# A change to a kernel

A Trainium2 kernel in Tile. Each change is traced through the code before it is run; then its result is given, and at the end why.

## The inputs

From the reference program:

~~~python
D_MODEL = 1024
BATCH = 1
SEQ = 256
DEPTH = 2
CHUNK = 64
HEAD_DIM = 64
N_SELF_HEADS = 12
N_DIFF_HEADS = 6
N_MEM_HEADS = 4
N_MEM = 256
SELF_WIDTH = N_SELF_HEADS * HEAD_DIM
MEM_WIDTH = N_MEM_HEADS * HEAD_DIM
IN_WIDTH = 3 * SELF_WIDTH + MEM_WIDTH
LEFT_CHUNKS = 8
BAND = (LEFT_CHUNKS + 1) * CHUNK
REL_CLIP = 128
N_REL = 2 * REL_CLIP + 1
Q_BLOCK = 128
D_FF = 2816
ROPE_THETA = 10000.0
EPS = 1e-6
NEG_INF = -1e30
N_MIXERS = 2
N_A_LAYERS = (DEPTH + 1) // 2
N_B_LAYERS = DEPTH // 2
kernel_name = 'hybrid_chunked_diff_memory_macaron'
_drawn_inputs = setup_inputs
def setup_inputs(seed: int = 0) -> dict:
    key = jax.random.key(seed)
    ks = iter(jax.random.split(key, 40))
    f32 = jnp.float32
    def nrm(shape, scale):
        return jax.random.normal(next(ks), shape, f32) * scale
    def gain(shape):
        return 1.0 + 0.02 * jax.random.normal(next(ks), shape, f32)
    x = nrm((BATCH, SEQ, D_MODEL), 1.0)
    mem = nrm((BATCH, N_MEM, D_MODEL), 1.0)
    offset = jax.random.randint(next(ks), (BATCH, 1), 0, SEQ, dtype=jnp.int32)
    positions = offset + jnp.arange(SEQ, dtype=jnp.int32)[None, :]
    return {
        'x': x,
        'mem': mem,
        'positions': positions,
        'ffn1_norm': gain((DEPTH, D_MODEL)),
        'ffn1_w_gate': nrm((DEPTH, D_MODEL, D_FF), D_MODEL ** -0.5),
        'ffn1_w_up': nrm((DEPTH, D_MODEL, D_FF), D_MODEL ** -0.5),
        'ffn1_w_down': nrm((DEPTH, D_FF, D_MODEL), D_FF ** -0.5),
        'mix_norm': gain((DEPTH, D_MODEL)),
        'mem_norm': gain((DEPTH, D_MODEL)),
        'w_in': nrm((DEPTH, D_MODEL, IN_WIDTH), D_MODEL ** -0.5),
        'w_mem_kv': nrm((DEPTH, D_MODEL, 2 * MEM_WIDTH), D_MODEL ** -0.5),
        'mem_q_norm': gain((DEPTH, HEAD_DIM)),
        'mem_k_norm': gain((DEPTH, HEAD_DIM)),
        'w_out': nrm((DEPTH, SELF_WIDTH + MEM_WIDTH, D_MODEL), (SELF_WIDTH + MEM_WIDTH) ** -0.5),
        'a_q_norm': gain((N_A_LAYERS, HEAD_DIM)),
        'a_k_norm': gain((N_A_LAYERS, HEAD_DIM)),
        'a_rel_bias': nrm((N_A_LAYERS, N_SELF_HEADS, N_REL), 0.1),
        'b_q_norm': gain((N_B_LAYERS, HEAD_DIM)),
        'b_k_norm': gain((N_B_LAYERS, HEAD_DIM)),
        'b_lambda_q1': nrm((N_B_LAYERS, HEAD_DIM), 0.1),
        'b_lambda_k1': nrm((N_B_LAYERS, HEAD_DIM), 0.1),
        'b_lambda_q2': nrm((N_B_LAYERS, HEAD_DIM), 0.1),
        'b_lambda_k2': nrm((N_B_LAYERS, HEAD_DIM), 0.1),
        'b_subln': gain((N_B_LAYERS, 2 * HEAD_DIM)),
        'ffn2_norm': gain((DEPTH, D_MODEL)),
        'ffn2_w_gate': nrm((DEPTH, D_MODEL, D_FF), D_MODEL ** -0.5),
        'ffn2_w_up': nrm((DEPTH, D_MODEL, D_FF), D_MODEL ** -0.5),
        'ffn2_w_down': nrm((DEPTH, D_FF, D_MODEL), D_FF ** -0.5),
    }
def setup_inputs(seed=0):
    import zlib
    import numpy as np
    out = dict(_drawn_inputs(seed))
    spreads = {}
    factors = {'ffn1_norm': 4.12,
     'mix_norm': 3.276,
     'mem_norm': 8.0,
     'mem_q_norm': 8.0,
     'mem_k_norm': 8.0,
     'a_q_norm': 8.0,
     'a_k_norm': 8.0,
     'a_rel_bias': 3.644,
     'b_q_norm': 6.294,
     'b_k_norm': 6.079,
     'b_lambda_q1': 4.823,
     'b_lambda_k1': 7.11,
     'b_lambda_q2': 3.791,
     'b_lambda_k2': 6.536,
     'b_subln': 131.037,
     'ffn2_norm': 4.786}
    for name, (base, spread) in spreads.items():
        noise = np.random.default_rng([zlib.crc32(name.encode()), seed]).standard_normal(out[name].shape)
        drawn = base * np.exp(spread * noise) if base else spread * noise
        out[name] = __import__('jax').numpy.asarray(drawn.astype(out[name].dtype))
    for name, factor in factors.items():
        out[name] = (out[name] * factor).astype(out[name].dtype)
    return out
~~~

## The kernel

This version passes the check below. Parts that the changes do not touch are left out, as marked.

~~~python
import math
from fractions import Fraction
from contextlib import ExitStack
import numpy as np
import concourse.bass as bass
import concourse.tile as tile
from concourse import bass_utils, mybir
from concourse.masks import make_identity
from concourse._compat import with_exitstack
F32 = mybir.dt.float32
F32R = mybir.dt.float32r
BF16 = mybir.dt.bfloat16
I32 = mybir.dt.int32
AF = mybir.ActivationFunctionType
ALU = mybir.AluOpType
AX = mybir.AxisListType
P = 128
D = 1024
SEQ = 256
DEPTH = 2
HD = 64
FF = 2816
NG = FF // 256
KT = D // P
EPS = 1e-6
NEG = -1e30
BIG = 3.0e38
MAGIC = 12582912.0
LAMBDA_INIT = 0.8 - 0.6 * math.exp(-0.3 * 1)
GC_FFN1, GC_MIX, GC_MEM, GC_FFN2 = 0, 16, 32, 48
GC_MQ, GC_MK, GC_AQ, GC_AK, GC_SUB = 64, 66, 68, 69, 70
NGC = 71
HOP = 0.22
T_MM = 0.216
T_TR = 0.107
SLACK = 0.4
AHEAD = 0
class Flow:
    def __init__(self):
        self.now = 0.0
        self.free = {"A": 0.0, "V": 0.0, "G": 0.0}
        self.threads = []
        self.idle = []
    def spawn(self, gen, idle=False):
        (self.idle if idle else self.threads).append([self.now, gen])
    def pe(self, dur):
        self.now += dur
        return self.now + HOP
    def eng(self, e, dur):
        self.free[e] = max(self.free[e], self.now) + dur
        return self.free[e] + HOP
    def act(self, n, extra=0.0):
        return self.eng("A", 0.15 + n / 1200.0 + extra)
    def dve(self, n, extra=0.0):
        return self.eng("V", 0.07 + n / 960.0 + extra)
    def pool(self, dur):
        return self.eng("G", dur)
    def _ready(self, th):
        w = th[0]
        return w() if callable(w) else w <= self.now
    def _resume(self, th, where):
        try:
            th[0] = next(th[1])
        except StopIteration:
            where.remove(th)
    def step(self):
        moved = False
        again = True
        while again:
            again = False
            ready = [th for th in self.threads if self._ready(th)]
            ready.sort(key=lambda th: -1.0 if callable(th[0]) else th[0])
            for th in ready:
                if self._ready(th):
                    self._resume(th, self.threads)
                    again = moved = True
            if not again:
                for th in list(self.idle):
                    if self._ready(th):
                        self._resume(th, self.idle)
                        again = moved = True
        return moved
    def _advance(self, limit=None):
        c = [th[0] for th in self.threads + self.idle if not callable(th[0])] + list(self.free.values())
        c = [t for t in c if t > self.now]
        if limit is not None:
            c.append(limit)
        assert c, "no step left to take"
        self.now = min(c)
    def until(self, cond):
        self.step()
        while not cond():
            self._advance()
            self.step()
    def at(self, t):
        self.step()
        while self.now < t:
            self._advance(t)
            self.step()
class Slots:
    def __init__(self, flow, pool, tag, n):
        self.flow, self.pool, self.tag, self.left = flow, pool, tag, n
    def has(self, n=1):
        return lambda: self.left >= n
    def take(self, shape, dt, name):
        assert self.left > 0, name
        self.left -= 1
        return self.pool.tile(shape, dt, tag=self.tag, name=name)
    def give(self, n=1):
        self.left += n
# ... lines 111 to 121 left out
):
    nc = tc.nc
    PSUM = bass.MemoryType.PSUM
    NRAW, NHL, NT2 = 3, 4, 19
    flow = Flow()
    const = ctx.enter_context(tc.tile_pool(name="const", bufs=1))
    wraw = ctx.enter_context(tc.tile_pool(name="wraw", bufs=NRAW))
    whl = ctx.enter_context(tc.tile_pool(name="whl", bufs=NHL))
    xtp = ctx.enter_context(tc.tile_pool(name="xtp", bufs=1))
    gp = ctx.enter_context(tc.tile_pool(name="gp", bufs=12))
    t2 = ctx.enter_context(tc.tile_pool(name="t2", bufs=NT2))
    sm = ctx.enter_context(tc.tile_pool(name="sm", bufs=48))
    pp = ctx.enter_context(tc.tile_pool(name="pp", bufs=8, space=PSUM))
    dram = ctx.enter_context(tc.tile_pool(name="dram", bufs=4, space=bass.MemoryType.DRAM))
    banks = Slots(flow, pp, "ps", 8)
    g4 = Slots(flow, gp, "g", 12)
    g2 = Slots(flow, t2, "t", NT2)
    ctx.enter_context(tc.manual_schedule())
    def small(shape, name):
        return sm.tile(shape, F32, tag="s", name=name)
    def bank(name, shape=(P, 4, P)):
        return banks.take(list(shape), F32, name)
    g1row = const.tile([16, P], F32, name="g1row")
    nc.scalar.dma_start(out=g1row, in_=ffn1_norm.rearrange("l (k p) -> (l k) p", p=P))
    xs = [const.tile([P, D], F32, name=f"x{tb}") for tb in range(2)]
    def load_x(tb, hf):
        nc.sync.dma_start(out=xs[tb][:, hf * 512:(hf + 1) * 512],
                          in_=x[0, tb * P:(tb + 1) * P, hf * 512:(hf + 1) * 512])
    load_x(0, 0)
    ident = const.tile([P, P], F32, name="ident")
    make_identity(nc, ident)
    nhalf = const.tile([P, 8], F32, name="nhalf")
    nc.gpsimd.memset(nhalf, -0.5)
    junk = const.tile([P, 512], BF16, name="junk")
    dummy = const.tile([P, 1], F32, name="dummy")
    nc.gpsimd.memset(dummy, 0.0)
    flip = const.tile([P, P], F32, name="flip")
# ... lines 159 to 162 left out
    def later(out_, in_):
        late_loads.append((out_, in_))
    def loaded():
        n = len(late_loads)
        yield lambda: late_done[0] >= n
        yield flow.now + 14.0
    late_done = [0]
    gcol = const.tile([P, NGC], F32, name="gcol")
    gcs = const.tile([P, 4], F32, name="gcs")
    def gain_columns():
        grow = const.tile([NGC - 16, P], F32, name="grow")
# ... lines 174 to 192 left out
        def __init__(self, parts):
            self.parts = parts
            self.raw = self.arrive = None
            self.block = [None] * 4
    class Item:
        def __init__(self, raws, uses=8, w=1):
            self.raws, self.uses = raws, uses
            self.hi = self.lo = None
            self.hit, self.lot, self.st = [None] * 7, [None] * 7, [None] * 4
            self.n, self.frees, self.takes, self.gives, self.guest = 1, 1, 0, 0, False
            self.sums, self.t = [], []
            self.index = len(items)
            w = 1 if len(items) < 2 else w
            self.units = [(self.own(q, w), q, w, None) for q in range(0, 4, w)]
            items.append(self)
        def own(self, q, w=1, i=0):
            return lambda: self.raws[i].raw[:, q * 512:(q + w) * 512]
        def part(self, lo, q, w=1):
            ts = self.lo if lo else self.hi
            if self.guest and q >= 4:
                return ts[q // 2 - 1].rearrange("p k t -> p (k t)")[:, q % 2 * 512:(q % 2 + w) * 512]
            return ts[q // 4][:, q % 4 * 512:(q % 4 + w) * 512]
# ... lines 215 to 219 left out
    LAT = 1.5
    at = [0]
    def add_raw(parts):
        chunks.append(Chunk(parts))
        return chunks[-1]
    def add_chunk(parts, uses=8, w=1):
        return Item([add_raw(parts)], uses, w)
    def loader():
        for i, c in enumerate(chunks):
            yield lambda: raw_left[0] > 0
            raw_left[0] -= 1
            c.raw = wraw.tile([P, 2048], F32, tag="raw", name=f"raw{i}")
            dma_free[0] = max(dma_free[0], flow.now)
            n = len(c.parts)
            lat = LAT if i > 1 else 0.6
            for j, (dst, src) in enumerate(c.parts):
# ... lines 236 to 246 left out
            if i == 1:
                for tb in range(2):
                    load_x(tb, 1)
                    dma_free[0] += 0.75
            if i > 4 and late_done[0] < len(late_loads):
                dst, src = late_loads[late_done[0]]
                late_done[0] += 1
                nc.sync.dma_start(out=dst, in_=src)
                dma_free[0] += 0.3
    def calm_a(i):
        return lambda: flow.free["A"] <= flow.now + SLACK or i <= at[0] + AHEAD
    def calm_v(i):
        return lambda: flow.free["V"] <= flow.now + SLACK or i <= at[0] + AHEAD
    def split_hi():
        for i, it in enumerate(items):
# ... lines 262 to 267 left out
            it.hi, it.lo = ([whl.tile([P, 2048], F32R, tag=x, name=f"{x}{i}_{j}") for j in range(it.n)]
                            for x in ("hi", "lo"))
            if it.guest:
                for x, ts in (("xh", it.hi), ("xl", it.lo)):
                    ts += [xtp.tile([P, KT, P], F32R, tag=f"{x}{j}", name=f"g{x}{j}") for j in range(2)]
# ... lines 273 to 281 left out
    def split_lo():
        for i, it in enumerate(items):
            if it.sums:
                yield lambda: all(r.raw is not None for r in it.raws) and g2.left >= it.takes + 2
                yield max(r.arrive for r in it.raws)
                it.t += [g2.take([P, 512], F32, "wsum") for _ in range(it.takes)]
# ... lines 288 to 300 left out
    def k4(t):
        return t.rearrange("p (k n) -> p k n", k=4)
    def k2(t):
        return t.rearrange("p (k n) -> p k n", k=2)
    def cols4(w, c, c0, n, o, pieces=1):
        st = 4 // pieces
        return [((lambda raw, a=a: k4(raw)[:, a:a + st, o:o + n]),
                 w[c * 512 + a * P:c * 512 + (a + st) * P, c0:c0 + n].rearrange("(k p) n -> p k n", p=P))
                for a in range(0, 4, st)]
    def rows2(w, r):
        return [(lambda raw: k2(raw), w[r * 256:(r + 1) * 256, :].rearrange("(k p) n -> p k n", p=P))]
    SEVEN = {(0, 1): (), (0, 2): (1, 4, 7), (1, 1): (1, 4, 7), (1, 2): (1, 3, 5, 7)}
    PAIR = {(0, 1): 4, (0, 2): 3, (1, 1): 3, (1, 2): 3}
    def turned2(w, r):
        src = w[r * 256:(r + 1) * 256, :].rearrange("(k b i) n -> b i k n", k=2, b=4)
        return [((lambda raw, b=b: k2(raw)[b::4]), src[b]) for b in range(4)]
    plan = {}
    WI = (((0, 256), (768, 256)), ((1536, 512),),
          ((256, 256), (1024, 256)), ((512, 256), (1280, 256)), ((2048, 256), (2304, 256)))
    WO = (0, 1, 2, 3)
    def seven_item(it, guest):
        r = [it.own(q) for q in range(4)]
        t = lambda j: lambda: it.t[j]
        it.n, it.uses, it.takes, it.gives, it.guest = 1 if guest else 2, 7, 4, 4, guest
        it.sums = [(r[1], r[0]), (r[3], t(0)), (r[3], r[1]), (r[2], t(1))]
        it.units = [(r[0], 0, 1, None), (r[2], 1, 1, None), (r[3], 2, 1, None)] + [(t(j), 3 + j, 1, j) for j in range(4)]
    def pair_items(raws):
        r11, r12, r22, r21 = raws
        def sums(need, x, y, held=None):
            it = Item(need, 4)
            it.t, it.takes = (held.t, 0) if held else ([], 4)
            at_ = lambda v, j: it.own(j, 1, v) if isinstance(v, int) else (lambda: v.t[j])
            it.sums = [(at_(x, j), at_(y, j)) for j in range(4)]
            it.units = [((lambda j=j: it.t[j]), j, 1, j) for j in range(4)]
            return it
        def plain(r, frees):
            it = Item([r], 4, 2)
            it.frees = frees
            return it
        made = {}
        def m1():
            made["b11"] = plain(r11, 0)
        def m5():
            made["t1"] = sums([r12, r11], 0, 1)
        def m7():
            made["t3"] = sums([r22, r12], 0, 1)
            made["t3"].gives = 4
        def m6():
            made["t2"] = sums([r22], 0, made["t1"], made["t1"])
            made["t2"].frees = 0
        def m3():
            made["b22"] = plain(r22, 1)
        def m2():
            made["b21"] = plain(r21, 0)
        def m4():
            made["t4"] = sums([r21], 0, made["t2"], made["t2"])
            made["t4"].gives = 4
        return made, dict(m1=m1, m5=m5, m7=m7, m6=m6, m3=m3, m2=m2, m4=m4)
    def plan_ffn(l, nm, wg, wu, wd):
        def parts(g, c):
            pieces = (4, 2)[len(chunks)] if len(chunks) < 2 else 1
            a = cols4(wg[l], c, g * 256, 256, 0, pieces)
            b = cols4(wu[l], c, g * 256, 256, 256, pieces)
            return [q for ab in zip(a, b) for q in ab]
        gu = {}
        pair = PAIR[l, nm]
        work = [(g, c) for g in range(NG) for c in range(2)]
        if (l, nm) == (0, 1):
            work[:4] = [(g, c) for c in range(2) for g in range(2)]
        if pair is not None:
# ... lines 371 to 375 left out
            for x in ("11", "m1", "p", "12", "m5", "p", "22", "m7", "p", "m6", "p", "m3", "p", "p", "21", "m2", "p", "m4"):
                work.append(next(p) if x == "p" else x)
            work += list(p)
            blocks = {"11": (pair, 0), "12": (pair + 1, 0), "22": (pair + 1, 1), "21": (pair, 1)}
# ... lines 380 to 382 left out
        for w in work:
            if w in ("11", "12", "22", "21"):
                chunks.append(which[w])
            elif isinstance(w, str):
                mk[w]()
# ... lines 388 to 393 left out
        dn = []
        for c in range(NG):
            dn.append(add_chunk(turned2(wd[l], c)))
            if c in SEVEN[l, nm]:
                seven_item(dn[-1], c != SEVEN[l, nm][0])
            elif c >= NG - 3:
                u = dn[-1].units
                u[1], u[2] = u[2], u[1]
        plan[l, nm, "dn"] = dn
    for l in range(DEPTH):
# ... lines 404 to 408 left out
        for blk in WI:
            ids = []
            for c in range(2):
                o, parts = 0, []
                for c0, n in blk:
                    parts += cols4(w_in[l], c, c0, n, o)
                    o += n
                ids.append(add_chunk(parts))
            plan[l, "in"].append(ids)
        plan[l, "out"] = [add_chunk(rows2(w_out[l], r)) for r in WO]
        plan_ffn(l, 2, ffn2_w_gate, ffn2_w_up, ffn2_w_down)
# ... lines 420 to 437 left out
    def turn(dst, src, flipped=False):
        nc.tensor.transpose(out=dst, in_=src, identity=flip if flipped else ident)
        return flow.pe(T_TR)
    def rsqrt(dst, ss, n, scale):
        v = small([P, 8], "v")
        nc.vector.tensor_scalar(out=v[:, :n], in0=ss, scalar1=scale, scalar2=EPS, op0=ALU.mult, op1=ALU.add)
        yield flow.dve(n)
        nc.gpsimd.tensor_tensor(out=dst, in0=v[:, :n], in1=nhalf[:, :n], op=ALU.pow)
        yield flow.pool(0.3 + 0.165 * n)
    class Xt:
        def __init__(self, keep=False):
            self.h = [xtp.tile([P, KT, P], F32R, tag=f"xh{tb}", name=f"xh{tb}") for tb in range(2)]
            self.l = [xtp.tile([P, KT, P], F32R, tag=f"xl{tb}", name=f"xl{tb}") for tb in range(2)]
            self.ss = [sm.tile([P, 2], F32, tag="xss", name="xss", bufs=4) for _ in range(2)]
            self.r = [sm.tile([P, 1], F32, tag="xr", name="xr", bufs=4) for _ in range(2)]
            self.t = [[None] * KT for _ in range(2)]
            self.rt = [None, None]
            self.done = [0, 0]
            self.keep, self.y, self.ft = keep, {}, [None] * 4
    def prep_half(xt, tb, hf, gc, wait=0.0):
        yield banks.has()
        tp = bank("xtp")
        for k in range(4):
            t = turn(tp[:, k, :], xs[tb][:, hf * 512 + k * P:hf * 512 + (k + 1) * P])
        yield t
        yield g2.has()
        y = g2.take([P, 4, P], F32, "y")
        ks = slice(hf * 4, hf * 4 + 4)
        g = gcol[:, gc + hf * 4:gc + hf * 4 + 4]
        nc.vector.tensor_tensor(out=y, in0=tp, in1=g.unsqueeze(2).broadcast_to([P, 4, P]), op=ALU.mult)
        banks.give()
        yield flow.dve(512)
        nc.scalar.copy(out=xt.h[tb][:, ks, :], in_=y)
        yield flow.act(512)
        nc.vector.tensor_sub(xt.l[tb][:, ks, :], y, xt.h[tb].bitcast(F32)[:, ks, :])
        if xt.keep:
            xt.y[tb, hf] = y
        else:
            g2.give()
        t = flow.dve(512)
        for k in range(hf * 4, hf * 4 + 4):
            xt.t[tb][k] = t
        flow.spawn(square(xt, tb, hf, flow.now + wait))
    def square(xt, tb, hf, t):
        yield t
        nc.scalar.activation(junk, xs[tb][:, hf * 512:(hf + 1) * 512], AF.Square,
                             accum_out=xt.ss[tb][:, hf:hf + 1])
        yield flow.act(512, 0.1)
        xt.done[tb] += 1
        if xt.done[tb] == 2:
            yield from prep_rstd(xt, tb)
    def prep_rstd(xt, tb):
        s = small([P, 1], "sst")
        nc.vector.tensor_add(s, xt.ss[tb][:, 0:1], xt.ss[tb][:, 1:2])
        flow.dve(1, 0.15)
        yield from rsqrt(xt.r[tb], s, 1, 1.0 / D)
        xt.rt[tb] = flow.now
    class Acc:
        def __init__(self):
            self.ps = [[bank(f"acc{tb}{hf}", (P, 512)) for hf in range(2)] for tb in range(2)]
            self.t = [[None, None], [None, None]]
    def finish(acc, tb, xt, gc, half):
        for hf in range(2):
            sl = slice(hf * 512, (hf + 1) * 512)
            yield lambda: acc.t[tb][hf] is not None
            yield acc.t[tb][hf]
            if xt is None and tb == hf == 1:
                for q, queue in enumerate((nc.sync, nc.scalar)):
                    part = slice(512 + 256 * q, 768 + 256 * q)
                    nc.vector.scalar_tensor_tensor(out=xs[1][:, part], in0=acc.ps[1][1][:, 256 * q:256 * q + 256],
                                                   scalar=0.5, in1=xs[1][:, part], op0=ALU.mult, op1=ALU.add)
                    queue.dma_start(out=out[0, P:2 * P, part], in_=xs[1][:, part])
                return
            if half:
                nc.vector.scalar_tensor_tensor(out=xs[tb][:, sl], in0=acc.ps[tb][hf], scalar=0.5, in1=xs[tb][:, sl],
                                               op0=ALU.mult, op1=ALU.add)
            else:
                nc.vector.tensor_add(xs[tb][:, sl], acc.ps[tb][hf], xs[tb][:, sl])
            banks.give()
            yield flow.dve(512)
            if xt is None:
                nc.sync.dma_start(out=out[0, tb * P:(tb + 1) * P, sl], in_=xs[tb][:, sl])
            else:
                yield from prep_half(xt, tb, hf, gc)
    def ffn(l, nm, xt, gc_next):
        hts = [None] * NG
        htt = [None] * NG
        sv = SEVEN[l, nm]
        prog = [-1]
        def evac(g, ps, end, gives=None):
            hb = None
            for tb in range(2):
                yield lambda: end[tb] is not None and xt.rt[tb] is not None
                yield end[tb]
                yield g2.has(3)
                sil = g2.take([P, 256], F32, "sil")
                nc.scalar.activation(sil, ps[tb][:, 0:256], AF.Silu, scale=xt.r[tb])
                yield flow.act(256)
                h = g2.take([P, 256], F32, "h")
                nc.vector.scalar_tensor_tensor(out=h, in0=ps[tb][:, 256:512], scalar=xt.r[tb], in1=sil,
                                               op0=ALU.mult, op1=ALU.mult)
                t = flow.dve(256, 0.06)
                g2.give()
                (gives or (banks, banks))[tb].give()
                if hb is None:
                    hb = g2.take([P, 4, 2, 2, 32], F32, "hb")
                yield t
                nc.vector.transpose(out=hb[:, :, tb].rearrange("p b f j -> p f b j"),
                                    in_=h.rearrange("p (f b i) -> p f b i", f=2, b=4))
                t = flow.dve(256, 0.05)
                g2.give()
            yield t
            hd = dram.tile([4, 32, 4, P], F32, tag="hd", name="hd")
            nc.sync.dma_start(out=hd.rearrange("a i b x -> (a i) (b x)"), in_=hb.rearrange("p b t f j -> p (b t f j)"))
            yield flow.now + 3.0
            g2.give()
            yield flow.now + 2.0
            yield g2.has()
            hr = g2.take([P, 4, P], F32, "hr")
            nc.sync.dma_start(out=hr, in_=hd.rearrange("a i b x -> (i b) a x"))
            yield flow.now + 6.5
            src = hr.rearrange("p a (c j) -> p c a j", c=4)
            if g in sv:
                yield from seven_forms(g, src)
                return
            yield g4.has()
            ht = g4.take([P, 2, 4, P], F32R, "ht")
            hi, lo = (ht[:, i].rearrange("p c (a j) -> p c a j", a=4) for i in range(2))
            nc.scalar.copy(out=hi, in_=src)
            yield flow.act(512)
            nc.vector.tensor_sub(lo, src, hi.bitcast(F32))
            t = flow.dve(512)
            g2.give()
            hts[g], htt[g] = ht, t
        def seven_forms(g, src):
            yield lambda: g4.left >= 2 and g2.left >= 4 and (sv.index(g) < 2 or prog[0] >= sv[1])
            ht = [g4.take([P, 8, P], F32R, "h7") for _ in range(2)]
            sf = g2.take([P, 4, P], F32, "sf")
# ... lines 576 to 586 left out
            for js, x, hi, lo in parts:
                nc.scalar.copy(out=hi, in_=x)
                ts.append(flow.act(P * (js.stop - js.start)))
            for (js, x, hi, lo), t in zip(parts, ts):
                yield t
# ... lines 592 to 595 left out
        def seven(c, ms):
            flow.until(lambda: hts[c] is not None)
            ht, first, last = hts[c], c == sv[0], c == sv[-1]
            for q, j, m in ((0, 0, 0), (1, 1, None), (2, 6, None), (3, 3, 1), (4, 4, 2), (5, 5, 3), (6, 2, None)):
                ps = ms[m] if m is not None else acc.ps[q // 6][q // 2 % 2 if q < 6 else 0]
                t = dense(ps, ht[0][:, j], ht[1][:, j], lambda: htt[c], dn[c], q,
                          first and m is not None, last and m is not None)
            g4.give(2)
            return t
        def seven_sums(ms, t):
            def into_x(tb, hf, v):
                sl = slice(hf * 512, (hf + 1) * 512)
                nc.vector.scalar_tensor_tensor(out=xs[tb][:, sl], in0=v, scalar=0.5, in1=xs[tb][:, sl],
                                               op0=ALU.mult, op1=ALU.add)
                flow.dve(512)
            def plus(o, v, m):
                nc.vector.tensor_add(o, v, m)
                return flow.dve(512)
# ... lines 614 to 639 left out
        def plain_chunk(g, c, tbs, ks=range(4)):
            if g not in open_:
                flow.until(banks.has(2))
                open_[g] = [bank(f"gu{tb}", (P, 512)) for tb in range(2)], [None, None]
                flow.spawn(evac(g, *open_[g]))
            ps, end = open_[g]
            for tb in tbs:
# ... lines 647 to 657 left out
        def pair_forms():
            yield lambda: len(xt.y) == 4 and g4.left >= 4 and ((l, nm) != (0, 1) or at[0] >= 5)
            y = xt.y
            fm = [g4.take([P, 2, 4, P], F32R, "xf") for _ in range(4)]
# ... lines 662 to 678 left out
            def plus(o, x, m):
                nc.vector.tensor_add(o, x, m)
                return flow.dve(512)
# ... lines 682 to 706 left out
        def product(m):
            name, left = {"m1": ("b11", (0, 0)), "m5": ("t1", 0), "m7": ("t3", 2), "m6": ("t2", 1), "m3": ("b22", 3),
                          "m2": ("b21", (0, 1)), "m4": ("t4", (1, 1))}[m]
            flow.until(banks.has())
            pb[m] = bank("pair_" + m, (P, 512))
            if m == "m1":
                flow.spawn(pair_sums())
                for e in range(2):
                    flow.spawn(evac(pair + e, pps[e], pend[e], (g2, g2)))
            for k in range(4):
                if isinstance(left, int):
                    flow.until(lambda: xt.ft[left] is not None)
                    f = xt.fm[left]
                    fh, fl, ready = f[:, 0, k, :], f[:, 1, k, :], lambda: xt.ft[left]
                else:
                    tb, kk = left[0], 4 * left[1] + k
                    fh, fl, ready = xt.h[tb][:, kk, :], xt.l[tb][:, kk, :], lambda: xt.t[tb][kk]
                t = dense(pb[m], fh, fl, ready, pit[name], k, k == 0, k == 3)
# ... lines 725 to 727 left out
        if pair is not None:
            flow.spawn(pair_forms())
        work = list(plan[l, nm, "work"])
        if (l, nm) != (0, 1):
# ... lines 732 to 744 left out
        flow.until(banks.has(4))
        acc = Acc()
        xt_room[0] = True
        dn = plan[l, nm, "dn"]
        def down(c, k, tb, hf):
            sl = slice(hf * 512, (hf + 1) * 512)
            flow.until(lambda: hts[c] is not None)
            ht = hts[c]
            return dense(acc.ps[tb][hf], ht[:, 0, 2 * tb + k, :], ht[:, 1, 2 * tb + k, :], lambda: htt[c], dn[c], 2 * k + hf,
                         c == 0 and k == 0, c == NG - 1 and k == 1)
        SPLIT = NG - 3
        for c in range(SPLIT):
            prog[0] = c
            if c in sv:
                if c == sv[0]:
                    flow.until(banks.has(4))
                    ms = [bank(f"m{j}", (P, 512)) for j in (1, 5, 6, 7)]
                t = seven(c, ms)
                if c == sv[-1]:
                    flow.spawn(seven_sums(ms, t))
                continue
            for k in range(2):
                for tb in range(2):
                    for hf in range(2):
                        down(c, k, tb, hf)
            g4.give()
            if (l, nm) == (0, 1) and c == 2:
                flow.spawn(memory_prep())
        if nm == 1:
            table_hint(AF.Exp)
        assert xt_room[0]
        xt_room[0] = False
        nxt = None if gc_next is None else Xt(nm == 2 and PAIR[l + 1, 1] is not None)
        for tb in range(2):
            flow.spawn(finish(acc, tb, nxt, gc_next, True))
            for hf in range(2):
                for c in range(SPLIT, NG):
                    for k in range(2):
                        t = down(c, k, tb, hf)
                acc.t[tb][hf] = t
        g4.give(NG - SPLIT)
        return nxt
    def table_hint(func):
        nc.scalar.activation(dummy, dummy, func)
        flow.act(1, 1.3)
    def head_norm(ps, nh, rstd, name):
        yield g2.has(4)
        sq = g2.take([P, nh * HD], F32, "sq")
        nc.scalar.activation(sq, ps, AF.Square, scale=rstd)
        yield flow.act(nh * HD)
        ss = small([P, 8], "hss")
        nc.vector.tensor_reduce(out=ss[:, :nh], in_=sq.rearrange("p (h d) -> p h d", d=HD), axis=AX.X, op=ALU.add)
        g2.give()
# ... lines 798 to 809 left out
    mrs = [const.tile([P, 1], F32, name=f"mr{tb}") for tb in range(2)]
    memd = []
    def through_dram(src, tag, n):
        d = dram.tile([4, 32, 4, P], F32, tag=tag, name=tag, bufs=n)
        nc.sync.dma_start(out=d.rearrange("a i b x -> (a i) (b x)"), in_=src.rearrange("p b t k j -> p (b t k j)"))
        return d
    def from_dram(d, name):
        r = g2.take([P, 4, 2, 2, 32], F32, name)
        nc.sync.dma_start(out=r.rearrange("p a t k j -> p a (t k j)"), in_=d.rearrange("a i b x -> (i b) a x"))
        return r
    def turn_blocks(dst, src):
        nc.vector.transpose(out=dst.rearrange("p b k j -> p k b j"),
                            in_=src.rearrange("p (k i b) -> p k b i", k=2, b=4))
        return flow.dve(256, 0.35)
    def memory_turn():
        yield lambda: at[0] >= 22
        ss = const.tile([P, 2, 4], F32, name="mss")
        ms, mt = [], []
        def load(q):
            m = g2.take([P, 2, 256], F32, "mem")
            nc.sync.dma_start(out=m, in_=mem[0, :, q * 256:(q + 1) * 256].rearrange("(b p) d -> p b d", p=P))
            ms.append(m)
            mt.append(flow.now + 9.0)
        yield g2.has(7)
        load(0)
        for q in range(4):
# ... lines 836 to 848 left out
            g2.give()
            memd.append(through_dram(xb, "md", 4))
            yield flow.now + 3.0
            g2.give()
# ... lines 853 to 855 left out
        for tb in range(2):
            yield from rsqrt(mrs[tb], s2[:, tb:tb + 1], 1, 1.0 / D)
    def memory_prep():
        yield lambda: len(memd) == 4 and g2.left >= 8
        rs = []
        for q in range(4):
            rs.append(from_dram(memd[q], "mr"))
            yield flow.now + 1.0
        yield flow.now + 4.0
# ... lines 865 to 896 left out
    def memory_kv(l):
        flow.until(lambda: l in memT and g4.left > 0 and g2.left > 0)
        mh, ml, tt = memT[l]
        km = g4.take([P, 2, 2, SEQ], F32R, f"km{l}")
# ... lines 901 to 903 left out
        def evac(ps, tb, t):
# ... lines 905 to 909 left out
            if tb == 0:
                yield g2.has()
                kb.append(g2.take([P, 4, 2, 2, 32], F32, "kb"))
            else:
                yield lambda: len(kb) > 0
            t = turn_blocks(kb[0][:, :, tb], nat)
            g2.give()
            yield t
            done.append(tb)
            if len(done) < 2:
                return
            d = through_dram(kb[0], "kd", 2)
# ... lines 922 to 941 left out
        for tb in range(2):
            for c in range(2):
                for k in range(4):
                    kk = 4 * c + k
                    sl = slice(tb * P, (tb + 1) * P)
                    t = dense(ps[tb], mh[c][:, k, sl], ml[c][:, k, sl], lambda: tt[kk], plan[l, "kv"][c], k,
                              kk == 0, kk == KT - 1)
            flow.spawn(evac(ps[tb], tb, t))
        g4.give(4)
    ropeC = const.tile([P, 2, 2, HD], F32, name="ropeC")
    ropeS = const.tile([P, 2, 2, HD], F32, name="ropeS")
    nlam = const.tile([P, 1], F32, name="nlam")
    def rope_setup():
        n = 64
        pi = const.tile([P, 2], I32, name="pos_i")
        later(pi, positions[0].rearrange("(b p) -> p b", p=P))
        invf = const.tile([P, 32], F32, name="invf")
        later(invf, inv_freq.partition_broadcast(P))
        gq = const.tile([P, 2, HD], F32, name="gqk")
# ... lines 961 to 964 left out
        w = g2.take([P, 8, n], F32, "ropew")
        ang, hi, lo, acc, a, b, fa, cs = (w[:, i, :] for i in range(8))
        pf = const.tile([P, 2], F32, name="pos_f")
        nc.gpsimd.tensor_copy(pf, pi)
        yield flow.pool(0.25)
        for tb in range(2):
# ... lines 971 to 973 left out
        hr = const.tile([P, n], F32R, name="ropehr")
# ... lines 975 to 980 left out
        def frac(dst, src):
            nc.gpsimd.tensor_scalar(out=b, in0=src, scalar1=MAGIC, scalar2=MAGIC, op0=ALU.add, op1=ALU.subtract)
            yield flow.pool(0.25)
            nc.gpsimd.tensor_sub(dst, src, b)
            yield flow.pool(0.25)
        left = Fraction(TWO_PI_INV_NUM, TWO_PI_INV_DEN)
        first = True
        for piece in range(5):
            e2 = 14 + 12 * piece
            cval = Fraction(round(left * (1 << e2)), 1 << e2)
            left -= cval
            for part in (hi, lo):
                nc.gpsimd.tensor_scalar(out=a, in0=part, scalar1=float(cval), scalar2=None, op0=ALU.mult)
# ... lines 994 to 1000 left out
                if first:
                    yield from frac(acc, a)
                    first = False
                else:
                    yield from frac(fa, a)
                    nc.gpsimd.tensor_add(acc, acc, fa)
                    yield flow.pool(0.25)
                    yield from frac(acc, acc)
        S2PI = 6.283185
        nc.gpsimd.tensor_scalar(out=a, in0=acc, scalar1=0.25, scalar2=None, op0=ALU.add)
# ... lines 1011 to 1013 left out
        nc.scalar.activation(sn, acc, AF.Sin, scale=S2PI)
# ... lines 1015 to 1031 left out
    def lambda_setup():
        lv = const.tile([P, 4, HD], F32, name="lv")
# ... lines 1034 to 1036 left out
        jk = const.tile([P, 2, HD], F32, name="ljk")
        e = const.tile([P, 2], F32, name="le")
# ... lines 1039 to 1045 left out
    def lambda_exp():
        e = lam_e[0]
        yield flow.now
        nc.scalar.activation(e, e, AF.Exp)
        yield flow.act(2)
        nc.vector.scalar_tensor_tensor(out=nlam, in0=e[:, 1:2], scalar=-LAMBDA_INIT, in1=e[:, 0:1],
                                       op0=ALU.add, op1=ALU.subtract)
        flow.dve(2)
    def mixer(l, xt, gc_next):
        typ_a = l % 2 == 0
        bias = {}
        V = [None, None]
# ... lines 1058 to 1062 left out
        def load_bias():
            for c in range(3):
                yield g4.has()
                b = g4.take([P, 4, SEQ], F32, f"bias{c}")
                nc.sync.dma_start(out=b, in_=bass.AP(tensor=a_rel_bias.tensor, offset=4 * c * 384,
                                                     ap=[[1, P], [384, 4], [1, SEQ]]))
                yield flow.now + 6.0
                nc.gpsimd.memset(b[64:128, :, 192:256], NEG)
                bias[c] = b
        def take_v():
            for tb in range(2):
                V[tb] = g4.take([P, 768], F32, f"V{tb}")
        def proj(i, evac):
            flow.until(banks.has(2))
            ps = [bank(f"pj{tb}", (P, 512)) for tb in range(2)]
            for tb in range(2):
                for c in range(2):
                    for k in range(4):
                        kk = 4 * c + k
                        t = dense(ps[tb], xt.h[tb][:, kk, :], xt.l[tb][:, kk, :], lambda: xt.t[tb][kk],
                                  plan[l, "in"][i][c], k, kk == 0, kk == KT - 1)
                flow.spawn(evac(ps[tb], tb, t))
        class Heads:
            def __init__(self):
                self.t = [None, None]
                self.k = None
# ... lines 1089 to 1149 left out
        def v_evac(ps, tb, t):
            yield t
            yield lambda: xt.rt[tb] is not None
            nc.scalar.activation(V[tb][:, 0:512], ps, AF.Copy, scale=xt.r[tb])
            Vt[0][tb] = flow.act(512)
            banks.give()
# ... lines 1156 to 1195 left out
        def scores(passes, nk):
            ss = [bank("S", (P, 2, 256)) for _ in range(2)]
            for pr in range(2):
                for e in range(2):
                    rows = slice(64 * e, 64 * e + 64)
                    for i, (q, k) in enumerate(passes):
                        nc.tensor.matmul(out=ss[e][:, pr, :nk], lhsT=q[rows, pr, :], rhs=k[rows, pr, :],
                                         start=i == 0, stop=i == len(passes) - 1)
                    t = flow.pe(nk / 2400.0 * (4 if len(passes) == 1 else 3))
            return [(s, t) for s in ss]
# ... lines 1206 to 1219 left out
        def attn_soft(passes, done, vsrc, vready, grp, tb, bias_t, nk):
# ... lines 1221 to 1225 left out
            for e in range(2):
# ... lines 1227 to 1238 left out
                else:
                    nc.vector.tensor_reduce(out=nm, in_=s[:, :, :nk], axis=AX.X, op=ALU.max, negate=True)
                    t = flow.dve(2 * nk)
                    src, sc = s, 1.0
                pes.append([pe, nm, src, sc, t])
            for e in range(2):
                pe, nm, src, sc, t = pes[e]
# ... lines 1246 to 1250 left out
                if bias_t is None:
                    banks.give()
                pes[e].append(t)
            yield t
            rs = small([P, 4], "rs")
# ... lines 1256 to 1258 left out
            for e in range(2):
                pe = pes[e][0]
                for pr in range(2):
                    nc.vector.tensor_scalar(out=pe[:, pr], in0=pe[:, pr], scalar1=rs[:, 2 * pr + e:2 * pr + e + 1],
                                            scalar2=None, op0=ALU.mult)
                    t = flow.dve(nk // 2, 0.03)
                pes[e].append(t)
            for e in range(2):
                yield pes[e][6]
                pt, t = yield from p_transpose(pes[e][0], nk, bias_t is not None)
                pts.append(pt)
            yield t
            yield lambda: vready() and banks.left > 0 and (grp in oT or g4.left > 0)
            if grp not in oT:
                oT[grp] = g4.take([P, 2, 2, SEQ], F32R, f"oT{grp}")
# ... lines 1274 to 1292 left out
        def attn_diff(passes, done, vsrc, vready, grp, tb, nk):
            yield lambda: banks.left >= 2 and g2.left >= 5
            ss = scores(passes, nk)
            done()
            sums = small([P, 4], "sums")
            es = []
            for e in range(2):
# ... lines 1300 to 1303 left out
                nm = small([P, 2], "nm")
                nc.vector.tensor_reduce(out=nm, in_=s[:, :, :nk], axis=AX.X, op=ALU.max, negate=True)
                t = flow.dve(2 * nk)
                es.append([g2.take([P, 2, nk], F32, "pe"), nm, t])
            for e in range(2):
                pe, nm, t = es[e]
# ... lines 1310 to 1331 left out
            yield t
            yield lambda: vready() and banks.left > 0
            av = bank("AV", (P, 4, P))[:, 0:2, :]
            for pr in range(2):
# ... lines 1336 to 1358 left out
        def three(qh, ql, k):
            return [(qh, k[:, 0]), (qh, k[:, 1]), (ql, k[:, 0])]
        def unit(c, tb):
# ... lines 1362 to 1371 left out
            if c == 3:
                km, vm, _ = kvres[l]
                ts_ = slice(tb * P, (tb + 1) * P)
                def done():
                    if tb == 1:
                        g4.give(2)
                yield from attn_soft(three(qm[0][:, 0, :, ts_], qm[0][:, 1, :, ts_], km), done,
                                     lambda kb, pr, e: vm[:, kb, pr * P + e * HD:pr * P + (e + 1) * HD], lambda: True,
                                     3, tb, None, SEQ)
                if tb == 1:
# ... lines 1382 to 1384 left out
                def vsrc(kb, pr, e=None):
                    c0 = (4 * c + 2 * pr + (e or 0)) * HD
                    return V[kb][:, c0:c0 + (P if e is None else HD)]
                def vready():
                    v = Vt[0] if c < 2 else Vt[1]
                    return all(v[j] is not None and v[j] <= flow.now for j in range(tb + 1))
                def done():
                    g2.give()
                    if tb == 1:
                        g4.give()
# ... lines 1395 to 1403 left out
        if typ_a:
            flow.spawn(load_bias())
            flow.spawn(lambda_exp())
        if l == 0:
            for ll in range(DEPTH):
                memory_kv(ll)
        for c, tb in ((0, 0), (0, 1), (1, 0), (1, 1), (2, 0), (3, 0), (2, 1), (3, 1)):
            flow.spawn(unit(c, tb))
        proj(0, qk_evac(0))
        flow.until(g4.has(2))
# ... lines 1414 to 1418 left out
        flow.until(banks.has(4))
        acc = Acc()
        nxt = Xt(PAIR[l, 2] is not None)
        ids = plan[l, "out"]
        def outp(i, k, tb, hf):
            grp = WO[i]
            sl = slice(hf * 512, (hf + 1) * 512)
            ts_ = slice(tb * P, (tb + 1) * P)
            flow.until(lambda: grp in ott and ott[grp][tb] is not None)
            t = oT[grp]
            return dense(acc.ps[tb][hf], t[:, 0, k, ts_], t[:, 1, k, ts_], lambda: ott[grp][tb], ids[i], 2 * k + hf,
                         i == 0 and k == 0, i == 3 and k == 1)
        for i in range(2):
# ... lines 1432 to 1435 left out
            g4.give()
        table = [False]
        for tb in range(2):
            flow.spawn(finish(acc, tb, nxt, gc_next, False))
            for hf in range(2):
                for i in range(2, 4):
                    for k in range(2):
                        t = outp(i, k, tb, hf)
                acc.t[tb][hf] = t
        table_hint(AF.Silu)
        g4.give(4)
        return nxt
    flow.spawn(loader(), idle=True)
    flow.spawn(split_hi(), idle=True)
    flow.spawn(split_lo(), idle=True)
    flow.step()
    xt = Xt(PAIR[0, 1] is not None)
    def start_gain():
        tp = bank("gps0")
        nc.tensor.transpose(out=tp[:, 0, :16], in_=g1row, identity=ident[:16, :16])
        yield flow.pe(T_TR)
        nc.vector.tensor_copy(gcol[:, 0:16], tp[:, 0, :16])
        banks.give()
        flow.dve(16)
        yield 4.0
        warm(2)
        yield 5.6
        warm(1)
    def start(tb, hf, t):
        yield t
        yield from prep_half(xt, tb, hf, GC_FFN1, 3.0)
    def warm(n):
        for _ in range(n):
            nc.tensor.matmul(out=wb[:, 0, :], lhsT=ident, rhs=ident, start=True, stop=True)
    wb = bank("warm")
    banks.give()
    warm(4)
    flow.now = 2.7
    flow.spawn(start_gain())
    for tb in range(2):
        for hf in range(2):
            flow.spawn(start(tb, hf, (3.4, 12.6, 5.8, 13.4)[2 * tb + hf]))
    flow.spawn(gain_columns())
    flow.spawn(rope_setup(), idle=True)
    flow.spawn(lambda_setup())
    flow.spawn(memory_turn())
    for l in range(DEPTH):
        xt = ffn(l, 1, xt, GC_MIX + l * KT)
        xt = mixer(l, xt, GC_FFN2 + l * KT)
        xt = ffn(l, 2, xt, None if l == DEPTH - 1 else GC_FFN1 + (l + 1) * KT)
    flow.until(lambda: not flow.threads)
TWO_PI_INV_DEN = 1 << 96
TWO_PI_INV_NUM = 12609553696233175933233255924
_INV_FREQ = [
    '0x1.0000000000000p+0', '0x1.7ff2220000000p-1', '0x1.1feb340000000p-1', '0x1.afd1360000000p-2',
# ... lines 1491 to 1498 left out
_INS = ['x', 'mem', 'positions', 'ffn1_norm', 'ffn1_w_gate', 'ffn1_w_up', 'ffn1_w_down',
# ... lines 1500 to 1503 left out
_OUTS = [((1, 256, 1024), 'float32')]
def kernel(**inputs):
# ... lines 1506 to 1512 left out
    def add(name, a):
        arrays[f"in_{name}_dram"] = a
        args.append(nc.dram_tensor(f"in_{name}_dram", a.shape, _mybir.dt.from_np(a.dtype), kind="ExternalInput").ap())
# ... lines 1516 to 1521 left out
    for i, (shape, dtype) in enumerate(_OUTS):
        dt = _mybir.dt.from_np(_np.dtype(dtype))
        args.append(nc.dram_tensor(f"out_{i}_dram", shape, dt, kind="ExternalOutput").ap())
    with _tile.TileContext(nc) as tc:
        kernel_body(tc, *args)
    r = _run(nc, [arrays], core_ids=[0])
    got = tuple(r.results[0][f"out_{i}_dram"] for i in range(len(_OUTS)))
    return got[0]
~~~

## The check

Each version is built for the chip and then run in the instruction-level simulator with its race detector on. The run must end, and the outputs must be finite and agree with the reference within bounds. A version can fail by a data race, a semaphore race, a deadlock, NaN or inf, wrong values, a read of memory that it has not written, or a refusal by the build. The simulator fills memory that was never written with NaN and refuses most reads of bytes that still belong to an earlier tile. Tile gives a tile its slot at its first write; tiles of one tag take their slots in the order in which the code first writes them, while other ready work may be reordered; a deadlock over slots is found when the kernel is built. The race detector takes semaphore waits and drains, with what follows from them, as order. Queue order serves between TensorE's matmuls and transposes, except in the row-tile case below; on another engine it does not order a compute instruction's write after an earlier compute instruction's read, whatever the distance. It also counts as data races, when nothing orders them, two engines on one PSUM bank and 32-partition quadrant, reads included; two matmuls from different row tiles of one tiling mode into one bank and quadrant; and two Pool instructions in which different Q7 cores both read or both write the same 16 partitions, the cores being counted from each operand's start partition. A wait on an engine's compute instruction covers its earlier compute instructions. Most reads of SBUF or PSUM bytes last written under another tensor's name are refused, padding included.

## Change 1, to the kernel above

~~~diff
--- before.py
+++ after.py
@@ -454,13 +454,14 @@
             self.rt = [None, None]
             self.done = [0, 0]
             self.keep, self.y, self.ft = keep, {}, [None] * 4
+    first_gain = []
     def prep_half(xt, tb, hf, gc, wait=0.0):
         yield banks.has()
         tp = bank("xtp")
         for k in range(4):
             t = turn(tp[:, k, :], xs[tb][:, hf * 512 + k * P:hf * 512 + (k + 1) * P])
         yield t
-        yield g2.has()
+        yield lambda: len(first_gain) > 0 and g2.left > 0
         y = g2.take([P, 4, P], F32, "y")
         ks = slice(hf * 4, hf * 4 + 4)
         g = gcol[:, gc + hf * 4:gc + hf * 4 + 4]
@@ -496,7 +497,7 @@
         def __init__(self):
             self.ps = [[bank(f"acc{tb}{hf}", (P, 512)) for hf in range(2)] for tb in range(2)]
             self.t = [[None, None], [None, None]]
-    def finish(acc, tb, xt, gc, half):
+    def finish(acc, tb, xt, gc, half, late=0.0):
         for hf in range(2):
             sl = slice(hf * 512, (hf + 1) * 512)
             yield lambda: acc.t[tb][hf] is not None
@@ -518,6 +519,7 @@
             if xt is None:
                 nc.sync.dma_start(out=out[0, tb * P:(tb + 1) * P, sl], in_=xs[tb][:, sl])
             else:
+                yield flow.now + late
                 yield from prep_half(xt, tb, hf, gc)
     def ffn(l, nm, xt, gc_next):
         hts = [None] * NG
@@ -551,7 +553,7 @@
             nc.sync.dma_start(out=hd.rearrange("a i b x -> (a i) (b x)"), in_=hb.rearrange("p b t f j -> p (b t f j)"))
             yield flow.now + 3.0
             g2.give()
-            yield flow.now + 2.0
+            yield flow.now + (8.0 if g < NG - 3 else 2.0)
             yield g2.has()
             hr = g2.take([P, 4, P], F32, "hr")
             nc.sync.dma_start(out=hr, in_=hd.rearrange("a i b x -> (i b) a x"))
@@ -776,7 +778,7 @@
         xt_room[0] = False
         nxt = None if gc_next is None else Xt(nm == 2 and PAIR[l + 1, 1] is not None)
         for tb in range(2):
-            flow.spawn(finish(acc, tb, nxt, gc_next, True))
+            flow.spawn(finish(acc, tb, nxt, gc_next, True, 4.0 if (l, nm) == (0, 1) else 0.0))
             for hf in range(2):
                 for c in range(SPLIT, NG):
                     for k in range(2):
@@ -1451,13 +1453,14 @@
     flow.step()
     xt = Xt(PAIR[0, 1] is not None)
     def start_gain():
+        yield 3.9
         tp = bank("gps0")
         nc.tensor.transpose(out=tp[:, 0, :16], in_=g1row, identity=ident[:16, :16])
         yield flow.pe(T_TR)
         nc.vector.tensor_copy(gcol[:, 0:16], tp[:, 0, :16])
         banks.give()
         flow.dve(16)
-        yield 4.0
+        first_gain.append(True)
         warm(2)
         yield 5.6
         warm(1)
@@ -1469,7 +1472,7 @@
             nc.tensor.matmul(out=wb[:, 0, :], lhsT=ident, rhs=ident, start=True, stop=True)
     wb = bank("warm")
     banks.give()
-    warm(4)
+    warm(5)
     flow.now = 2.7
     flow.spawn(start_gain())
     for tb in range(2):
~~~

### Trace

1. Hunks in order.
 - `first_gain = []` is a Python list. In `prep_half`, `yield g2.has()` becomes `yield lambda: len(first_gain) > 0 and g2.left > 0`, before `y` (tag "t") and the read of `gcol`.
 - `finish` gains `late=0.0`.
 - `yield flow.now + late` is added before `yield from prep_half`, after the accumulator bank is given back.
 - In `evac`, the gap between giving `hb` and loading `hr` from `hd` becomes 8.0 for g < 8, still 2.0 for g = 8, 9, 10. This touches DRAM tag "hd" (bufs=4) and tag "t".
 - `ffn` passes 4.0 for (0,1), otherwise 0.0.
 - `start_gain` starts with `yield 3.9`; `yield 4.0` becomes `first_gain.append(True)`.
 - `warm(4)` becomes `warm(5)` on the bank of `wb`.

2. Who writes `gcol[:, 0:16]` before the first read? The thread for (0,0) starts at 3.4, takes bank "xtp", issues four transposes of `xs[0]`, then meets the new condition. `start_gain` wakes at 3.9, issues its transpose, yields `flow.pe(T_TR)` (about 0.33 later), issues `nc.vector.tensor_copy(gcol[:, 0:16], tp[:, 0, :16])` and only then appends. The multiply that reads `gcol` is emitted after that copy under the same tile name. The delayed start alone would have put the read first; the condition in `prep_half` closes that.

3. Can the condition hang the flow? `start_gain` waits only on numbers: 3.9, the PE time and 5.6. `_advance` moves to them. The list is never emptied, so later calls reduce to `g2.left > 0`. The check and `g2.take` sit in one resumption, so no other thread takes the slot between them.

4. `bank("gps0")` has no `has()` before it. At 3.9 the holders are one "xtp", the two "gu" banks that `plain_chunk` opens before it must wait for `xt.t`, and possibly something from `gain_columns`, whose body is partly left out. From the printed lines 5 of 8 remain, so the assert holds. On the PE queue the xs transposes now precede the gain transpose; the former wait for the load of xs and the latter for `g1row`, neither of which depends on the other.

5. `wb` is given back at once yet is written again after `append` and at 5.6. Could another tile need its slot before that last write? Tiles first written by then: "warm", "xtp" of (0,0), "gps0", and perhaps two "gu". (1,0) starts at 5.8 and the others at 12.6 and 13.4. That is at most 5 plus whatever `gain_columns` has, against 8 slots. The fifth warm matmul adds one more write to the same tile with `start=True`. All are TensorE writes of a full 128-row operand, and the Trainium skill's TensorE page says matmuls start and complete in program order. Nobody reads `wb`. Nothing races there.

6. The "hd" tiles are not counted by `Slots`. A tile is open from its write to the `hr` DMA: 3.0 + 8.0 = 11 µs of flow time, plus any wait for one "t" slot.

7. How fast do groups finish? A plain group has 2 chunks × 4 k × 2 tb = 16 `dense` calls. `dense` is left out; with three passes of `T_MM = 0.216` a call is about 0.65, so a group is about 10.4 µs.
 - First trips, (0,1): the order (0,0), (1,0), (0,1), (1,1) ends g0 and g1 about 5.2 apart and g2 10.4 later. The first is read at 11, so at most two are open, or three with jitter.
 - Middle: the pair's two `evac` threads end after `m3` and after `m4`. Plain groups around them end no closer than about 10.4, so an 11 µs window holds at most two of them.
 - Last: g = 8, 9, 10 keep 5 µs, so one of them is open at a time.

8. Does starvation of "t" slots stretch the window? `evac` needs `g2.has(3)` to begin a block, while `hr` needs only one, so a shortage stops new `hd` tiles earlier than it stops reads, apart from threads already past their take. During the longer gap the thread holds no "t" slot, since `hb` was given back before it. The count stays at most four on these lines.

9. Does a late `hr` upset `g4`? `ht` or `h7` is taken later, so `pair_forms` and others find more slots free. Consumers use `flow.until(lambda: hts[c] is not None)`. The gap for g = 7 exceeds that for g = 8 by 6 µs, less than the time between their ends, so the order of these two groups' takes stays. For a seven-form group past the second, the test `prog[0] >= sv[1]` still guards the take.

10. Ordering of `hd` itself: the write and read name the same DRAM tile, so the dependency is tracked and a longer gap only moves the read later. `hb` is given back at the unchanged time.

11. `late = 4.0` after ffn (0,1). The bank is given before the delay, so other threads may take it. By `memory_kv` both threads have returned their hf = 0 bank; at most two accumulators stay. `memory_kv` uses banks evacuated by its own threads, and `proj(0)` holds two. That leaves 8 − 2 − 2 = 4 for the "xtp" tiles, so `prep_half` can proceed. `proj` waits through the ready lambda on `xt.t`, which `prep_half` sets. The units need projection output before they ask for banks. No cycle appears. Lines of `memory_kv` left out are not judged.

12. Between the update of xs and its transpose in `prep_half`, does anyone else write xs? In the printed lines only this thread's own halves do; `seven_sums` is partly left out, but its `into_x` adds belong before the final accumulation, and delay only widens that separation. New `Xt` tiles (tags xh, xl, bufs=1) are first written later than before, and `xt_room[0] = False` keeps guests out. With `late` 0.0 the extra yield is due at once and only lets other ready threads interleave; each take is still guarded in its own resumption.

13. Weighing: no operand, shape or space changes. The riskiest read is `gcol` in the first `prep_half`, closed by `len(first_gain) > 0` behind the tensor_copy. The forecast is that the version passes.

Verdict before the run: it passes the check (chance of passing: 85 in 100).

### Result

The version passed the check. It also gave the right result on a Trainium2 chip.

## Why change 1 passed

A near version read memory that it had not written, or went out of bounds:

~~~text
RuntimeError: Attempt to read data for sbuf tensor gcol_103 (id: 14) accessed memory that's uninitialized
~~~

From that version to this one:

~~~diff
--- before.py
+++ after.py
@@ -455,4 +455,5 @@
             self.done = [0, 0]
             self.keep, self.y, self.ft = keep, {}, [None] * 4
+    first_gain = []
     def prep_half(xt, tb, hf, gc, wait=0.0):
         yield banks.has()
@@ -461,5 +462,5 @@
             t = turn(tp[:, k, :], xs[tb][:, hf * 512 + k * P:hf * 512 + (k + 1) * P])
         yield t
-        yield g2.has()
+        yield lambda: len(first_gain) > 0 and g2.left > 0
         y = g2.take([P, 4, P], F32, "y")
         ks = slice(hf * 4, hf * 4 + 4)
@@ -1460,4 +1461,5 @@
         banks.give()
         flow.dve(16)
+        first_gain.append(True)
         warm(2)
         yield 5.6
~~~

The weak place is the first read of `gcol`. `start_gain` now begins with `yield 3.9`, while the thread for tb 0, hf 0 starts at 3.4. Its four transposes bring `flow.now` to about 3.83, and `yield t` is due at about 4.05. `start_gain` issues its transpose at 3.9 and resumes at about 4.23 to emit `nc.vector.tensor_copy(gcol[:, 0:16], tp[:, 0, :16])`. With only `yield g2.has()`, the multiply that reads `gcol` is emitted before that copy, so Tile sees no earlier write to depend on.

The line that keeps it right is `yield lambda: len(first_gain) > 0 and g2.left > 0`, because `first_gain.append(True)` stands after the copy. Once the copy is traced first, Tile orders the read behind it.

The near version lacks exactly the list, the condition and the append, and its run stopped with an uninitialized read of `gcol_103`. The message names the tensor but not the instruction; the differing lines hold back only the multiply in `prep_half`, so that multiply is the reader. The rule comes from the check's text and the message: a read of memory never written, like this multiply's, is refused. That Tile derives order from the accesses as traced comes from its description.

The trace in hindsight. The forecast was right. Step 2 decided it: it put the thread at 3.4 against the wake at 3.9 and stated that the delayed start alone would put the read first, which the near version's run bears out. Recounted, the delay it gives is 0.107 + 0.22 = 0.327, and the read would be due about 0.18 before the copy. Steps 7 and 9 rest on a guessed `dense` time, about 0.65 per call, since its body is left out. Step 7 also places the ends of the pair's two `evac` threads after `m3` and after `m4`; `pair_sums` is left out, so the printed lines do not show this. Steps 4, 5, 11 and 12 lean on partly left-out bodies. The result settles that no build deadlock arises and that the banks suffice; it does not confirm the count of at most four open "hd" tiles.

To carry over. When a change delays the thread that writes a shared tile in a kernel whose issue order follows a modelled clock, compute the model times of the writer and the first reader, and look for an explicit condition that makes the write be emitted first.
